# A change to a kernel

A Trainium2 kernel in raw Bass for eight cores. Each change is traced through the code before it is run; then its result is given, and at the end why.

## The inputs

From the reference program:

~~~python
D_MODEL = 1024
BATCH = 8
SEQ = 4096
DEPTH = 1
POOL_WIDTH = D_MODEL // 2
POOL_WINDOWS = (2, 4, 8, 16)
POOL_GROUPS = len(POOL_WINDOWS)
POOL_GROUP_DIM = POOL_WIDTH // POOL_GROUPS
HEAD_DIM = 64
ATTN_WIDTH = D_MODEL - POOL_WIDTH
ATTN_HEADS = ATTN_WIDTH // HEAD_DIM
MIX_WIDTH = POOL_WIDTH + ATTN_WIDTH
MOBA_BLOCK = 256
MOBA_TOPK = 3
Q_CHUNK = 128
ROPE_THETA = 10000.0
MEM_LEN = 256
XATTN_HEADS = 4
XATTN_HEAD_DIM = D_MODEL // XATTN_HEADS
D_FF = 2816
CONV_WIDTH = 3
EPS = 1e-6
def setup_inputs(seed: int = 0) -> dict:
    key = jax.random.key(seed)
    ks = jax.random.split(key, 24)
    f32 = jnp.float32
    def nrm(k, shape, scale):
        return jax.random.normal(k, shape, f32) * scale
    def gain(k, shape):
        return 1.0 + 0.1 * jax.random.normal(k, shape, f32)
    L = DEPTH
    return {
        'x': jax.random.normal(ks[0], (BATCH, SEQ, D_MODEL), f32),
        'mem': jax.random.normal(ks[1], (BATCH, MEM_LEN, D_MODEL), f32),
        'norm_mix_g': gain(ks[2], (L, D_MODEL)),
        'w_in': nrm(ks[3], (L, D_MODEL, POOL_WIDTH + 3 * ATTN_WIDTH), D_MODEL ** -0.5),
        'pool_w': nrm(ks[4], (L, POOL_GROUPS, POOL_GROUP_DIM, POOL_GROUP_DIM), POOL_GROUP_DIM ** -0.5),
        'pool_scale': gain(ks[5], (L, POOL_WIDTH)),
        'q_norm_g': gain(ks[6], (L, HEAD_DIM)),
        'k_norm_g': gain(ks[7], (L, HEAD_DIM)),
        'w_out': nrm(ks[8], (L, MIX_WIDTH, D_MODEL), MIX_WIDTH ** -0.5),
        'norm_xattn_g': gain(ks[9], (L, D_MODEL)),
        'norm_mem_g': gain(ks[10], (L, D_MODEL)),
        'w_xq': nrm(ks[11], (L, D_MODEL, D_MODEL), D_MODEL ** -0.5),
        'w_xkv': nrm(ks[12], (L, D_MODEL, 2 * D_MODEL), D_MODEL ** -0.5),
        'xq_norm_g': gain(ks[13], (L, XATTN_HEAD_DIM)),
        'xk_norm_g': gain(ks[14], (L, XATTN_HEAD_DIM)),
        'w_xo': nrm(ks[15], (L, D_MODEL, D_MODEL), D_MODEL ** -0.5),
        'norm_ffn_g': gain(ks[16], (L, D_MODEL)),
        'w_up': nrm(ks[17], (L, D_MODEL, 2 * D_FF), D_MODEL ** -0.5),
        'conv_w': nrm(ks[18], (L, CONV_WIDTH, 2 * D_FF), CONV_WIDTH ** -0.5),
        'conv_b': nrm(ks[19], (L, 2 * D_FF), 0.01),
        'w_down': nrm(ks[20], (L, D_FF, D_MODEL), D_FF ** -0.5),
    }
~~~

## The kernel

This version passes the check below. Parts that the changes do not touch are left out, as marked.

~~~python
from contextlib import ExitStack
import numpy as np
import concourse.bass as bass
import concourse.mybir as mybir
from concourse.bass_utils import run_bass_kernel_spmd
F32 = mybir.dt.float32
BF16 = mybir.dt.bfloat16
AF = mybir.ActivationFunctionType
ALU = mybir.AluOpType
P = 128
T = 512
NT = 8
S = 4096
D = 1024
KC = 8
# ... lines 16 to 22 left out
V_GMIX, V_GX, V_GMEM, V_GFFN, V_PSC, V_QG, V_KG, V_XQG, V_XKG, V_CW, V_CB, NV = 0, 8, 16, 24, 32, 36, 37, 38, 40, 42, 174, 218
# ... lines 24 to 32 left out
UNITS = [8 * (2 * a + 4) for a in range(NT)]
UNIT0 = [sum(UNITS[:a]) for a in range(NT + 1)]
MIXER = {0: ("u", 0), 3: ("pw", 0), 4: ("u", 1), 9: ("pw", 1), 10: ("u", 2), 17: ("pw", 2), 18: ("u", 3), 26: ("pw", 3)}
def ring_entries(i):
    mixer = [MIXER[k] for k in sorted(MIXER)] if i + 1 < NT else []
# ... lines 38 to 40 left out
    for n in range(2 * NC):
        if i + 1 < NT and n in MIXER:
# ... lines 43 to 45 left out
ENTRIES = [len(ring_entries(i)) for i in range(-1, NT)]
ENTRY0 = {i: sum(ENTRIES[:i + 1]) for i in range(-1, NT + 1)}
PIECES = {"u": (0, 4, 8), "gate": (0, 4, 8), "val": (0, 4, 8), "pw": (0, 1), "down": (0, 6, 12, 17, 22)}
def together(i):
    a = i + 1
    units = attention_units(a) if a < NT else []
    squares = list(range(KC)) if a + 1 < NT else []
# ... lines 53 to 65 left out
    def unit(m):
        if m >= 3 and m - 3 in begins:
            values(m - 3)
        order.append(("scores", m))
        if m >= 2 and m - 2 not in begins:
            values(m - 2)
    def values(m):
        order.append(("values", m))
        kind, h, kt = units[m]
        if kind == "single" and kt == 4 * a + 3:
            order.append(("end", h))
            if h % 2:
                later.extend([("rec", h - 1), ("rec", h), ("mix", h // 2)])
    for n, (e, k0, k1) in enumerate(pieces):
# ... lines 80 to 84 left out
        if m == len(units) and done < 0:
            if units:
                values(m - 2)
                values(m - 1)
# ... lines 89 to 117 left out
    if done < 0 and units:
        values(m - 2)
        values(m - 1)
    order += later
    order += [("square", c) for c in squares]
    if a + 1 < NT:
        order.append(("squares", 0))
    return units, entries, order
def build_program():
# ... lines 127 to 133 left out
    w_qk = din("w_qk", [8, P, 1024])
# ... lines 135 to 159 left out
    XT = sb("XT", [P, KC, T], F32)
    XS = sb("XS", [P, 4, T], F32)
    OST = sb("OST", [P, 2, T], F32)
    HT = sb("HT", [P, KC, T], BF16)
# ... lines 164 to 167 left out
    R_N = sb("R_N", [P, T], F32)
    R_1 = sb("R_1", [P, T], F32)
    SQX = sb("SQX", [P, 2, T], BF16)
    ACC = sb("ACC", [P, T], F32)
# ... lines 172 to 195 left out
    PL = bf(10288, 512)
# ... lines 197 to 224 left out
    def vcol(c):
        return VEC[:, c:c + 1]
    def sem(name):
        return es.enter_context(nc.semaphore(name))
    ld_sp, ld_cb, ld_pool, ld_mem, ld_cos, ld_sin, st_k = (
        sem(n) for n in ("ld_sp", "ld_cb", "ld_pool", "ld_mem", "ld_cos", "ld_sin", "st_k"))
    ld_x = [sem(f"ld_x{c}") for c in range(KC)]
    st_y = [sem(f"st_y{s}") for s in range(2)]
    ld_xs = [sem(f"ld_xs{s}") for s in range(4)]
    ld_k = [sem(f"ld_k{s}") for s in range(2)]
    ld_w = [sem(f"ld_w{s}") for s in range(SLOTS)]
    st_w = [sem(f"st_w{s}") for s in range(SLOTS)]
    pe_sm, pe_mk, pe_mv, pe_s1, pe_qk, pe_sa, pe_rot, pe_gate, pe_v, pe_bias, pe_u, pe_pw, pe_s, pe_o = (
        sem(n) for n in ("pe_sm", "pe_mk", "pe_mv", "pe_s1", "pe_qk", "pe_sa", "pe_rot", "pe_gate", "pe_v", "pe_bias",
                         "pe_u", "pe_pw", "pe_s", "pe_o"))
    pe_wo, pe_ss, pe_xq, pe_sx, pe_xs, pe_xd, pe_xo, pe_xw, pe_up, pe_dn = (
        sem(n) for n in ("pe_wo", "pe_ss", "pe_xq", "pe_sx", "pe_xs", "pe_xd", "pe_xo", "pe_xw", "pe_up", "pe_dn"))
    a_sm, a_rm, a_s1, a_rn1, a_sa, a_r2, a_xsb, a_v, a_bias, a_pt = (
        sem(n) for n in ("a_sm", "a_rm", "a_s1", "a_rn1", "a_sa", "a_r2", "a_xsb", "a_v", "a_bias", "a_pt"))
    a_ss, a_rn, a_sx, a_xr2, a_xpt, a_rden, a_conv, a_tanh = (
        sem(n) for n in ("a_ss", "a_rn", "a_sx", "a_xr2", "a_xpt", "a_rden", "a_conv", "a_tanh"))
    v_init, v_mh, v_mk, v_mv, v_ht1, v_t1, v_t2, v_fin, v_km, v_g, v_bb, v_pl, v_end, v_mix, a_end = (
        sem(n) for n in ("v_init", "v_mh", "v_mk", "v_mv", "v_ht1", "v_t1", "v_t2", "v_fin", "v_km", "v_g", "v_bb",
# ... lines 248 to 254 stand in the diff
        what = (key[0], key[2]) if len(key) == 3 else None
        again = what in kept
        place = None
        n = len(loads)
        if what and not again:
            place = kept[what] = len(kept)
            stores[n % SLOTS] += 1
        first[key] = n
        cols = src.shape[1]
        loads.append((kept_d[kept[what], :, 0:cols] if again else src, done, count, place, stores[n % SLOTS]))
    for i in range(-1, NT):
        a = i + 1
        if i >= 0:
# ... lines 268 to 279 stand in the diff
        if i < 0:
            for j in range(4):
                weight(("xkv", 4 + j), w_xkv[4 + j], pe_mv, 2 * j + 2)
        if i >= 0:
            for j in range(4):
                weight(("xo", i, j), w_xo[j], pe_xw, 8 * i + 2 * j + 2)
        for kind, g in ring_entries(i):
            if kind == "u":
                weight(("u", a, g), w_u[g], pe_u, 4 * a + g + 1)
            if kind == "gate":
                weight(("up", i, g), w_up[g], pe_up, 44 * i + 2 * g + 2)
            if kind == "down":
                for half in range(2):
                    weight(("down", i, 2 * g + half), w_dn[2 * g + half], pe_dn, 16 * i + 2 * g + half + 1)
    def w_slot(n):
        cols = loads[n][0].shape[1]
        return WR[:, n % SLOTS, 0:cols]
    def mask_no(a):
        return max(a - 2, 0)
    def sp_program(sp):
        sp.dma_start(out=VEC[:], in_=vecs_d).then_inc(ld_sp, 16)
        def stage(a, n):
            if n >= 4:
                if n < 12:
                    sp.wait_ge(g_sq, 8 * (a - 1) + n - 3)
                else:
                    sp.wait_ge(v_ht1, 8 * a + n - 11)
            elif a > 1:
# ... lines 308 to 314 left out
        def residual(i, oc):
            sp.dma_start(out=XT[:, oc, :], in_=xT[:, oc, i * T:(i + 1) * T]).then_inc(ld_x[oc], 16)
# ... lines 317 to 319 left out
        for i in range(-1, NT):
            a = i + 1
            if a < NT:
# ... lines 323 to 341 left out
            if a + 1 < NT:
# ... lines 343 to 345 left out
            for what, m in order:
# ... lines 347 to 351 left out
                elif what == "square":
                    stage(a + 1, m + 4)
                elif what == "empty" and entries[m][0] == "down":
                    oc = entries[m][1]
                    sp.wait_ge(v_empty, ENTRY0[i] + m + 1)
                    if i + 1 < NT:
                        residual(i + 1, oc)
                    sp.dma_start(out=yT[:, oc, i * T:(i + 1) * T], in_=OST[:, oc % 2, :]).then_inc(st_y[oc % 2], 16)
        for s in range(2):
            sp.wait_ge(st_y[s], 16 * 4 * NT)
    def pool_program(pool):
        pool.dma_start(out=CB[:], in_=cst_d).then_inc(ld_cb, 16)
        own_n = [0]
        def own(ins):
            ins.then_inc(g_own, 1)
            own_n[0] += 1
        def own_wait():
            pool.wait_ge(g_own, own_n[0])
        def load(n):
            if n >= len(loads):
                return
            if n >= SLOTS:
                _, done, count, place, upto = loads[n - SLOTS]
                pool.wait_ge(done, count)
                if place is not None:
                    pool.wait_ge(st_w[n % SLOTS], 16 * upto)
            pool.dma_start(out=w_slot(n), in_=loads[n][0]).then_inc(ld_w[n % SLOTS], 16)
        def store(n):
            if n < len(loads) and loads[n][3] is not None:
                pool.wait_ge(ld_w[n % SLOTS], 16 * (n // SLOTS + 1))
                pool.dma_start(out=kept_d[loads[n][3], :, 0:loads[n][0].shape[1]], in_=w_slot(n)).then_inc(st_w[n % SLOTS], 16)
# ... lines 383 to 388 stand in the diff
        def middle(i):
            a, main, ahead = i + 1, i >= 0, i + 1 < NT
            if main:
                for j in range(4):
                    refill("out", i, j)
# ... lines 394 to 411 stand in the diff
                rope_add(a, 7)
                refill("v", a, 1)
            if not main:
                for j in range(4):
                    refill("xkv", 4 + j)
# ... lines 417 to 422 stand in the diff
                pool.wait_ge(v_empty, ENTRY0[i] + ring_entries(i).index(("u", g)) + 1)
                own(pool.tensor_copy(UB[:, 0:16], UH[:, g, :]))
                own_wait()
            elif s == 1:
                own(pool.tensor_copy(UH[:, g, :], UB[:, 512:528]))
            else:
                n = s - 2
                src = (UB, SA, SBb, SA)[n]
                dst = (SA, SBb, SA, SBb)[n]
                sh, lo = 2 ** n, 2 ** (n + 1) - 1
                if n:
                    own_wait()
                ins = pool.tensor_tensor(dst[:, lo:528], src[:, lo:528], src[:, lo - sh:528 - sh], op=ALU.add)
                if n == g:
                    ins.then_inc(g_sum, 1)
                else:
                    own(ins)
        def square(a, c):
            pool.wait_ge(ld_xs[c % 4], 16 * ((16 * (a - 1) + c) // 4 + 1))
            x = XS[:, c % 4, :]
            if c == 0:
                pool.tensor_tensor(ACC[:], x, x, op=ALU.mult).then_inc(g_sq, 1)
                return
            own(pool.tensor_tensor(x, x, x, op=ALU.mult))
            own_wait()
            pool.wait_ge(g_sq, 8 * (a - 1) + c)
            if c < 7:
                pool.tensor_tensor(ACC[:], ACC[:], x, op=ALU.add).then_inc(g_sq, 1)
# ... lines 451 to 455 left out
            pool.tensor_tensor(SQX[:, 0, :], ACC[:], x, op=ALU.add).then_inc(g_sq, 1)
# ... lines 457 to 463 left out
        for i in range(-1, NT):
# ... lines 465 to 467 left out
            for what, m in order:
                if what == "empty":
                    kind, g = entries[m]
                    if kind == "u":
                        refill("u", a, g)
                    elif kind == "val":
                        refill("up", i, g)
                    elif kind == "down":
                        refill("down", i, 2 * g)
                        refill("down", i, 2 * g + 1)
                elif what == "gated":
                    pool.wait_ge(v_empty, ENTRY0[i] + entries.index(("val", m)) + 1)
                    pool.tensor_tensor(VL[m % 2], GA[m % 2], VL[m % 2], op=ALU.mult).then_inc(g_mul, 1)
                elif what == "sum":
                    sums(i, *m)
                elif what == "square":
                    square(a + 1, m)
    def pe_program(pe):
        pe.wait_ge(ld_cb, 16)
        def weights(*key):
# ... lines 488 to 493 stand in the diff
                               start=(k == 0), stop=(k == KC - 1))
            return mm
        def memory_squares():
            for c in range(KC):
                pe.wait_ge(a_sm, c + 1)
                pe.matmul(PSB[3][:, 0:256], ONES, SQM[:, c % 2, 0:256], start=(c == 0), stop=(c == 7)).then_inc(pe_sm, 1)
        def memory_keys(hd):
            wt = weights("xkv", hd)
            if hd == 0:
                pe.wait_ge(v_mh, 8)
            if hd >= 2:
                pe.wait_ge(v_mk, 2 * (hd - 2) + 2)
            for dc in range(2):
                project(2 * (hd % 2) + dc, wt, dc, HT, cols=256).then_inc(pe_mk, 1)
        def memory_key_squares(hd):
            pe.wait_ge(a_r2, 2 * hd + 7)
            for dc in range(2):
                pe.wait_ge(a_sm, 8 + 2 * hd + dc + 1)
                pe.matmul(PSB[B_SQ][:, 0:256], ONES, SQM[:, dc, 0:256], start=(dc == 0), stop=(dc == 1)).then_inc(pe_sm, 1)
        def memory_values():
            pe.wait_ge(v_mk, 8)
            for g in range(8):
# ... lines 516 to 518 left out
                for k in range(KC):
                    mm = pe.matmul(PSB[g % 4][:, 0:256], HT[:, k, (g % 2) * 128:(g % 2 + 1) * 128], wt[:, k, :],
# ... lines 521 to 528 left out
        def qk_project(a, n):
            wt = weights("qk", a, n)
            if n == 0:
                pe.wait_ge(a_rn1, 2 * a + 1)
                pe.wait_ge(v_ht1, 8 * a + 8)
            elif n == 1:
                pe.wait_ge(v_empty, ENTRY0[a - 1])
            else:
                pe.wait_ge(v_t1, 8 * a + n - 1)
            project(4 + n % 2, wt, 0, HT1).then_inc(pe_qk, 1)
        def qk_squares(a, n, main):
# ... lines 540 to 542 left out
            elif n >= 4 and main:
                pe.wait_ge(a_xr2, 8 * (a - 1) + 2 * (n - 4) + 1)
            elif n >= 4:
# ... lines 546 to 549 left out
        def qk_rotate(a, n):
            pe.wait_ge(a_xsb, 8 * a + n + 1)
            if n:
                pe.wait_ge(v_t2, 8 * a + n)
            pe.matmul(PSB[B_ROT], ROTM, XSB[:, n % 2, :], start=True, stop=True).then_inc(pe_rot, 1)
        def values(a, g, wt):
            s = g % 4
            if g < 2:
                pe.wait_ge(v_t1, 8 * a + 7 + g)
            else:
                pe.wait_ge(a_v, 8 * a + g - 1)
            for k in range(KC):
                mm = pe.matmul(PSB[4 + g % 2][:, 0:256], HT1[:, k, s * 128:(s + 1) * 128], wt[:, k, :], start=(k == 0),
                               stop=(k == KC - 1))
            mm.then_inc(pe_v, 1)
# ... lines 565 to 579 left out
                pe.wait_ge(a_bias, 8 * m + b - 1)
            for hl in range(4):
                h = 4 * (b % 2) + hl
                mm = pe.matmul(PSB[(5, 7)[b % 2]][0:80, hl * 128:(hl + 1) * 128], BB[:, 128 * ((b // 2) % 2) + 16 * h:128 * ((b // 2) % 2) + 16 * h + 80], IDENT,
                               start=True, stop=True)
            mm.then_inc(pe_bias, 1)
        def out_project(i, oc):
            if oc == 0:
                pe.wait_ge(v_mix, 4 * (i + 1))
                pe.wait_ge(a_pt, UNIT0[i + 1])
            if oc >= 3:
                pe.wait_ge(v_xadd, 16 * i + oc - 2)
            project(oc % 3, weights("out", i, oc // 2) if oc % 2 == 0 else
                    w_slot(first["out", i, oc // 2]).rearrange("p (k n) -> p k n", n=256), oc % 2, MIX).then_inc(pe_wo, 1)
        def xq_project(i, hd):
            wt = weights("xq", i, hd)
            if hd >= 2:
                pe.wait_ge(v_xqd, 8 * i + 2 * (hd - 2) + 2)
# ... lines 598 to 604 stand in the diff
        def xq_squares(i, hd, ahead):
            if ahead:
                pe.wait_ge(a_r2, 16 * (i + 1) + 2 * hd + 7)
            elif hd:
                pe.wait_ge(a_xr2, 8 * i + 2 * hd - 1)
            for dc in range(2):
                pe.wait_ge(a_sx, 8 * i + 2 * hd + dc + 1)
                pe.matmul(PSB[B_SQ], ONES, SQX[:, dc, :], start=(dc == 0), stop=(dc == 1)).then_inc(pe_sx, 1)
        def cross_scores(i, hd):
            pe.wait_ge(v_xqd, 8 * i + max(2 * hd + 2, 6))
            if hd:
                pe.wait_ge(a_xpt, 8 * i + 2 * hd)
            for mt in range(2):
                for dc in range(2):
                    mm = pe.matmul(PSB[mt], XK[:, hd * 2 + dc, mt * 128:(mt + 1) * 128], XQ[:, hd * 2 + dc, :],
                                   start=(dc == 0), stop=(dc == 1))
                mm.then_inc(pe_xs, 1)
        def cross_values(i, hd, ahead):
            pe.wait_ge(a_xpt, 8 * i + 2 * hd + 2)
            if hd == 0:
                pe.wait_ge(v_xqd, 8 * i + 8)
                if ahead:
# ... lines 627 to 652 left out
        def middle(i):
            a, main, ahead = i + 1, i >= 0, i + 1 < NT
            if main:
                for oc in range(8):
                    out_project(i, oc)
                    if oc >= 2:
                        added_squares(16 * i, oc - 2, 3)
            if not main:
                memory_squares()
            if ahead:
                qk_project(a, 0)
            if main:
                added_squares(16 * i, 6, 3)
                added_squares(16 * i, 7, 3)
            if ahead:
                qk_project(a, 1)
                qk_squares(a, 0, main)
                qk_rotate(a, 0)
                qk_project(a, 2)
                qk_squares(a, 1, main)
                qk_project(a, 3)
# ... lines 674 to 697 stand in the diff
                cross_scores(i, 1)
            if ahead:
                qk_rotate(a, 7)
                values(a, 2, wt)
                values(a, 3, wt)
            if main:
                cross_values(i, 0, ahead)
                cross_scores(i, 2)
            if ahead:
                wt = weights("v", a, 1)
                values(a, 4, wt)
                values(a, 5, wt)
            if main:
                cross_values(i, 1, ahead)
                cross_scores(i, 3)
            if ahead:
                values(a, 6, wt)
            if main:
                cross_values(i, 2, ahead)
            if ahead:
                values(a, 7, wt)
            if not main:
                memory_values()
            if main:
                cross_values(i, 3, ahead)
                for oc in range(8):
                    xo_project(i, oc)
                    if ahead and a >= 2:
# ... lines 726 to 730 left out
                    if oc >= 2:
                        if oc == 2 and ahead:
                            pe.wait_ge(a_v, 8 * a + 8)
                        added_squares(16 * i + 8, oc - 2, B_O)
        def stretch(i):
# ... lines 736 to 739 left out
            if a < NT:
# ... lines 741 to 747 left out
            for what, m in order:
# ... lines 749 to 771 left out
                elif what == "values":
# ... lines 773 to 777 left out
                    if kt == 0 and h == 0 and main:
                        pe.wait_ge(a_rn, 4 * i + 3)
# ... lines 780 to 790 left out
                elif what == "squares":
                    pe.wait_ge(v_end, 8 * (a + 1))
                    pe.wait_ge(a_end, 8 * (a + 1))
                    pe.wait_ge(g_sq, 8 * (a + 1))
                    pe.matmul(PSB[B_O], ONES, SQX[:, 0, :], start=True, stop=True).then_inc(pe_s1, 1)
                elif what == "mm":
# ... lines 797 to 808 left out
                    elif kind == "pw":
                        pe.wait_ge(v_pl, 4 * a + g + 1)
                        pe.matmul(PSB[bank], PW[:, g, :], PL, start=True, stop=True).then_inc(pe_pw, 1)
                    elif kind == "down":
                        for k in range(k0, k1):
                            if k % 11 == 0:
                                wt = weights("down", i, 2 * g + k // 11)
                            else:
                                wt = w_slot(first["down", i, 2 * g + k // 11]).rearrange("p (k n) -> p k n", n=128)
                            if g == 0 and k >= 18:
                                pe.wait_ge(v_act, NC * i + k + 1)
                            elif g == 0 and k == 0:
                                pe.wait_ge(v_act, NC * i + 18)
                            mm = pe.matmul(PSB[bank], wt[:, k % 11, :], ACTT[:, k, :], start=(k == 0), stop=(k == NC - 1))
                            if k % 11 == 10:
                                mm.then_inc(pe_dn, 1)
                    else:
                        if k0 == 0 and kind == "gate":
                            weights("up", i, g)
                        wt = w_slot(first["up", i, g]).rearrange("p (k n) -> p k n", n=256)
# ... lines 829 to 835 stand in the diff
                        if k1 == KC:
                            mm.then_inc(pe_up, 1)
        for c in range(KC):
            first_norm(c)
        for i in range(-1, NT):
            middle(i)
            if i < 0:
                pe.wait_ge(ld_pool, 16 * 3)
                pe.wait_ge(v_mv, 8)
            stretch(i)
    def act_program(act):
        act.wait_ge(ld_sp, 16)
        act.wait_ge(v_init, 1)
        def inverse_root(dst, acc, mean_of, done, count):
            act.activation(dst, acc, AF.Ln, bias=VEPS, scale=1.0 / mean_of).then_inc(done, 1)
            act.wait_ge(done, count + 1)
            act.activation(dst, dst, AF.Exp, scale=-0.5).then_inc(done, 1)
        def memory_norm():
# ... lines 854 to 859 left out
            inverse_root(R_N[:, 0:256], PSB[3][:, 0:256], float(D), a_rm, 0)
        def memory_key_squares(hd):
            for dc in range(2):
                act.wait_ge(pe_mk, 2 * hd + dc + 1)
                if hd:
                    act.wait_ge(pe_sm, 8 + 2 * (hd - 1) + dc + 1)
                act.activation(SQM[:, dc, 0:256], PSB[2 * (hd % 2) + dc][:, 0:256], AF.Square).then_inc(a_sm, 1)
        def memory_root(hd):
            act.wait_ge(pe_sm, 8 + 2 * hd + 2)
            if hd >= 2:
                act.wait_ge(v_mk, 2 * (hd - 2) + 2)
            inverse_root(R2x[hd % 2][:, 0:256], PSB[B_SQ][:, 0:256], 256.0, a_rm, 2 * hd + 2)
        def first_norm(c):
            act.wait_ge(ld_x[c], 16)
            if c >= 2:
                act.wait_ge(pe_s1, c - 1)
            act.activation(SQX[:, c % 2, :], XT[:, c, :], AF.Square).then_inc(a_s1, 1)
        def added_squares(i, n, oc):
            act.wait_ge(v_xadd, n + oc + 1)
            if n + oc >= 2:
                act.wait_ge(pe_ss, n + oc - 1)
# ... lines 881 to 887 stand in the diff
            if 8 * a + n >= 2:
                act.wait_ge(pe_sa, 8 * a + n - 1)
                act.wait_ge(pe_rot, 8 * a + n - 1)
            act.activation(SQA[:, n % 2, :], PSB[4 + n % 2], AF.Square).then_inc(a_sa, 1)
            act.activation(XSB[:, n % 2, :], PSB[4 + n % 2], AF.Copy, scale=vcol(V_KG if n < 4 else V_QG)).then_inc(a_xsb, 1)
        def qk_root(a, n):
            act.wait_ge(pe_sa, 8 * a + n + 1)
            if n >= 2:
                act.wait_ge(v_fin, 8 * a + n - 1)
            inverse_root(R2s[n % 2], PSB[B_SQ], 64.0, a_r2, 16 * a + 2 * n)
        def values(a, g):
            act.wait_ge(pe_v, 8 * a + g + 1)
            jj, s = g // 4, g % 4
            dst = VA[:, 4 * a + s, 2 * jj:2 * jj + 2, :].rearrange("p c (e d) -> p c e d", e=3)[:, :, 0:3:2, :]
            act.activation(dst, PSB[4 + g % 2][:, 0:256].rearrange("p (c e d) -> p c e d", c=2, e=2),
                           AF.Copy).then_inc(a_v, 1)
        def bias(a, b):
# ... lines 905 to 908 left out
        def xq_squares(i, hd):
            for dc in range(2):
                act.wait_ge(pe_xq, 8 * i + 2 * hd + dc + 1)
                if hd:
                    act.wait_ge(pe_sx, 8 * i + 2 * (hd - 1) + dc + 1)
                elif i + 1 < NT:
                    act.wait_ge(pe_s1, 9 + i)
                act.activation(SQX[:, dc, :], PSB[2 * (hd % 2) + dc], AF.Square).then_inc(a_sx, 1)
        def xq_root(i, hd):
            act.wait_ge(pe_sx, 8 * i + 2 * hd + 2)
            if hd >= 2:
                act.wait_ge(v_xqd, 8 * i + 2 * (hd - 2) + 2)
            inverse_root(R2x[hd % 2], PSB[B_SQ], 256.0, a_xr2, 8 * i + 2 * hd)
        def cross_scores(i, hd):
            for mt in range(2):
                n = 2 * hd + mt
                act.wait_ge(pe_xs, 8 * i + n + 1)
                if hd >= 2:
                    act.wait_ge(pe_xo, 8 * i + 2 * (hd - 2) + 2)
                act.activation(PT[:, n % 4, :], PSB[mt], AF.Exp, scale=1.0 / 16.0).then_inc(a_xpt, 1)
# ... lines 929 to 935 left out
        def middle(i):
            a, main, ahead = i + 1, i >= 0, i + 1 < NT
            if ahead:
# ... lines 939 to 942 left out
            if main:
                for oc in range(8):
                    added_squares(i, 16 * i, oc)
            else:
                memory_norm()
            if ahead:
                if main:
                    act.wait_ge(v_pl, 4 * a)
                    act.wait_ge(v_act, NC * i)
                qk(a, 0)
            if main:
                norm(i, 0, 3)
            if ahead:
                qk(a, 1)
                qk_root(a, 0)
                qk(a, 2)
                qk_root(a, 1)
# ... lines 960 to 980 stand in the diff
                cross_scores(i, 1)
            if ahead:
                values(a, 2)
                values(a, 3)
            if main:
                cross_root(i, 0)
                cross_scores(i, 2)
            if ahead:
                values(a, 4)
                values(a, 5)
            if main:
                cross_root(i, 1)
                cross_scores(i, 3)
            if ahead:
                values(a, 6)
            if main:
                cross_root(i, 2)
            if ahead:
                values(a, 7)
            if main:
                cross_root(i, 3)
                for oc in range(8):
                    if oc >= 4 and ahead and a >= 2:
# ... lines 1004 to 1008 left out
                norm(i, 1, B_O)
        def stretch(i):
# ... lines 1011 to 1013 left out
            if a < NT:
                act.wait_ge(v_fin, 8 * (a + 1))
            for what, m in order:
# ... lines 1017 to 1024 left out
                elif what == "end":
# ... lines 1026 to 1030 left out
                elif what == "empty" and entries[m][0] in ("gate", "val"):
# ... lines 1032 to 1039 left out
                    act.activation(dst, pp, AF.Identity, bias=vcol(V_CB + ch), scale=vcol(V_CW + ch * 3 + 2))
                    act.activation(ZZ[:, ch, :], pp[:, T - 2:T], AF.Copy).then_inc(a_conv, 1)
                elif what == "gated":
# ... lines 1043 to 1048 left out
        for i in range(-1, NT):
            middle(i)
            stretch(i)
    def dve_program(dve):
        own_n = [0]
        def own(ins):
            ins.then_inc(v_own, 1)
            own_n[0] += 1
        def own_wait():
            dve.wait_ge(v_own, own_n[0])
# ... lines 1059 to 1065 left out
        dve.tensor_scalar(VEC[:, V_CW + 66:V_CW + 132], VEC[:, V_CW + 66:V_CW + 132], 0.5, None, op0=ALU.mult)
        dve.tensor_scalar(VEC[:, V_CB + 22:V_CB + 44], VEC[:, V_CB + 22:V_CB + 44], 0.5, None, op0=ALU.mult)
        dve.memset(EPSV[:], EPS).then_inc(v_init, 1)
        dve.wait_ge(v_init, 1)
        def memory_norm():
            dve.wait_ge(a_rm, 2)
            for c in range(KC):
                dve.scalar_tensor_tensor(HT[:, c, 0:256], MTF[:, c, :], vcol(V_GMEM + c), R_N[:, 0:256], op0=ALU.mult,
                                         op1=ALU.mult).then_inc(v_mh, 1)
        def memory_keys(hd):
            dve.wait_ge(a_rm, 2 * hd + 4)
            for dc in range(2):
                dve.scalar_tensor_tensor(XK[:, 2 * hd + dc, :], PSB[2 * (hd % 2) + dc][:, 0:256], vcol(V_XKG + dc),
                                         R2x[hd % 2][:, 0:256], op0=ALU.mult, op1=ALU.mult).then_inc(v_mk, 1)
# ... lines 1080 to 1083 left out
        def first_norm(a, c):
# ... lines 1085 to 1090 left out
            dve.scalar_tensor_tensor(HT1[:, c, :], XS[:, c % 4, :] if a else XT[:, c, :], vcol(V_GMIX + c), R_1[:], op0=ALU.mult,
                                     op1=ALU.mult).then_inc(v_ht1, 1)
        def norm(i, which, chunks):
            for c in chunks:
                if c == 0:
                    dve.wait_ge(a_rn, 4 * i + 2 * which + 2)
                dve.scalar_tensor_tensor(HT[:, c, :], XT[:, c, :], vcol((V_GFFN if which else V_GX) + c), R_N[:],
                                         op0=ALU.mult, op1=ALU.mult).then_inc(v_ht, 1)
        def add(i, which, oc):
            if which == 0:
                dve.wait_ge(ld_x[oc], 16 * (i + 1))
            dve.wait_ge(pe_xw if which else pe_wo, 8 * i + oc + 1)
            dve.tensor_tensor(XT[:, oc, :], PSB[oc % 3], XT[:, oc, :], op=ALU.add).then_inc(v_xadd, 1)
        def t1(a, n):
            if n == 0:
                dve.wait_ge(ld_cos, 16 * (a + 1))
                dve.wait_ge(ld_sin, 16 * (a + 1))
            dve.wait_ge(a_xsb, 8 * a + n + 1)
            if n >= 2:
                dve.wait_ge(v_fin, 8 * a + n - 1)
            dve.scalar_tensor_tensor(T1s[n % 2], PSB[4 + n % 2], vcol(V_KG if n < 4 else V_QG), COS, op0=ALU.mult,
                                     op1=ALU.mult).then_inc(v_t1, 1)
        def t2(a, n):
            dve.wait_ge(pe_rot, 8 * a + n + 1)
            dve.tensor_tensor(T2s[n % 2], PSB[B_ROT], SIN, op=ALU.mult).then_inc(v_t2, 1)
        def fin(a, n):
            T1, R2 = T1s[n % 2], R2s[n % 2]
            dve.wait_ge(g_add, 8 * a + n + 1)
# ... lines 1119 to 1123 left out
            for par in range(2):
                if n < 4:
                    x, z = 256 * par, 256 * par + 256
                    last = dve.scalar_tensor_tensor(KN[:, n, x:z], T1[:, x:z], 1.0, R2[:, x:z], op0=ALU.mult, op1=ALU.mult,
                                                    accum_out=KMF[:, n, par:par + 1])
                else:
                    h, lo, hi = 2 * (n % 4) + par, 64 * par, 64 * par + 64
                    last = dve.tensor_tensor(QTA[0:64, h, :], T1[lo:hi, :], R2[lo:hi, :], op=ALU.mult)
# ... lines 1132 to 1136 left out
        def masks(a, s):
# ... lines 1138 to 1141 left out
            if s == 0:
                dve.wait_ge(pe_gate, 4 * m + 4)
                own(dve.memset(G_, -1e30))
                own_wait()
# ... lines 1146 to 1152 left out
            own(last)
            own_wait()
# ... lines 1155 to 1157 left out
                              op=ALU.is_lt).then_inc(v_bb, 1)
        def xqd(i, hd):
            dve.wait_ge(a_xr2, 8 * i + 2 * hd + 2)
            for dc in range(2):
                dve.scalar_tensor_tensor(XQ[:, 2 * hd + dc, :], PSB[2 * (hd % 2) + dc], vcol(V_XQG + dc), R2x[hd % 2],
                                         op0=ALU.mult, op1=ALU.mult).then_inc(v_xqd, 1)
        def xod(i, hd):
            dve.wait_ge(a_rden, 8 * i + 2 * hd + 2)
            if hd == 0 and i + 1 < NT:
                dve.wait_ge(st_k, 64 * (i + 2))
            for dch in range(2):
                dve.wait_ge(pe_xo, 8 * i + 2 * hd + dch + 1)
                dve.tensor_tensor(XO[:, 2 * hd + dch, :], PSB[(3, 7)[dch]], RDEN, op=ALU.mult).then_inc(v_xod, 1)
        def middle(i):
            a, main, ahead = i + 1, i >= 0, i + 1 < NT
            for c in range(KC):
                if ahead:
                    first_norm(a, c)
# ... lines 1176 to 1189 stand in the diff
            t1(a, 0)
            if main:
                norm(i, 0, (0, 1))
            t1(a, 1)
            t2(a, 0)
            if main:
                norm(i, 0, (2, 3))
# ... lines 1197 to 1214 stand in the diff
                    key_means(a)
            t2(a, 7)
            fin(a, 7)
            if not main:
                memory_values()
            if main:
                for hd in range(4):
                    xod(i, hd)
                for oc in range(8):
# ... lines 1224 to 1230 stand in the diff
            u0, e0 = UNIT0[a], ENTRY0[i]
            def emptied(e):
                kind, g = entries[e]
                pp = PSB[5 + e % 3]
                if kind == "u":
                    dve.wait_ge(pe_u, 4 * a + g + 1)
                    if g:
                        dve.wait_ge(v_pl, 4 * a + g)
                        dve.wait_ge(g_sum, 4 * a + g)
                    dve.tensor_copy(UB[:, 16:528], pp).then_inc(v_empty, 1)
                elif kind == "pw":
                    dve.wait_ge(pe_pw, 4 * a + g + 1)
                    if g == 0 and main:
                        dve.wait_ge(pe_wo, 8 * (i + 1))
                    dve.tensor_scalar(MIX[:, g, :], pp, vcol(V_PSC + g), None, op0=ALU.mult).then_inc(v_empty, 1)
                elif kind == "down":
                    dve.wait_ge(pe_dn, 16 * i + 2 * g + 2)
                    if 8 * i + g >= 2:
                        dve.wait_ge(st_y[g % 2], 16 * (4 * i + g // 2))
                    dve.tensor_tensor(OST[:, g % 2, :], pp, XT[:, g, :], op=ALU.add).then_inc(v_empty, 1)
                else:
# ... lines 1252 to 1255 left out
                    own(dve.scalar_tensor_tensor(A[:, 1:T], pp[:, 0:T - 1], vcol(V_CW + ch * 3 + 1), A[:, 1:T], op0=ALU.mult,
                                                 op1=ALU.add))
                    own_wait()
                    own(dve.scalar_tensor_tensor(A[:, 2:T], pp[:, 0:T - 2], vcol(V_CW + ch * 3), A[:, 2:T], op0=ALU.mult,
# ... lines 1260 to 1263 left out
            def carry():
                cw = VEC[:, V_CW:V_CW + 132].rearrange("p (c j) -> p c j", j=3)
                dve.wait_ge(v_empty, e0 + entries.index(("val", NC - 1)) + 1)
                own(dve.tensor_tensor(ZT[:, 0, :], ZZ[:, :, 0], cw[:, :, 0], op=ALU.mult))
                own(dve.tensor_tensor(ZT[:, 1, :], ZZ[:, :, 1], cw[:, :, 1], op=ALU.mult))
                own_wait()
                own(dve.tensor_tensor(ZC[:, :, 0], ZT[:, 0, :], ZT[:, 1, :], op=ALU.add))
                own(dve.tensor_tensor(ZC[:, :, 1], ZZ[:, :, 1], cw[:, :, 0], op=ALU.mult))
                own_wait()
            def pooled(g):
                w = 2 ** (g + 1)
                src = (SA, SBb, SA, SBb)[g]
                dve.wait_ge(g_sum, 4 * a + g + 1)
                if g:
                    dve.wait_ge(pe_pw, 4 * a + g)
                last = dve.scalar_tensor_tensor(PL, src[:, 16:528], 1.0 / w, UB[:, 16:528], op0=ALU.mult, op1=ALU.subtract)
                if a == 0:
                    own(last)
                    if g == 0:
                        dve.wait_ge(ld_sp, 32)
                    own(dve.tensor_tensor(TMP16, src[:, 16:32], INVC[:, g * 16:(g + 1) * 16], op=ALU.mult))
                    own_wait()
                    last = dve.tensor_tensor(PL[:, 0:16], TMP16, UB[:, 16:32], op=ALU.subtract)
                last.then_inc(v_pl, 1)
            for what, m in order:
                if what == "empty":
                    emptied(m)
                elif what == "act":
                    dve.wait_ge(a_tanh, NC * i + m + 1)
                    dve.wait_ge(g_mul, NC * i + m + 1)
                    dve.scalar_tensor_tensor(ACTT[:, m, :], TH, 1.0, VL[m % 2], op0=ALU.add,
                                             op1=ALU.mult).then_inc(v_act, 1)
                elif what == "pooled":
                    pooled(m)
                elif what == "end":
# ... lines 1299 to 1303 left out
                elif what == "rec":
# ... lines 1305 to 1307 left out
                    own(dve.reciprocal(DN[:, x:z], DN[:, x:z]))
                elif what == "mix":
                    own_wait()
                    dve.wait_ge(v_end, 8 * a + 2 * m + 2)
                    dve.tensor_tensor(MIX[:, 4 + m, :], OC, DN, op=ALU.mult).then_inc(v_mix, 1)
        for i in range(-1, NT):
# ... lines 1314 to 1356 left out
def kernel(x, mem, norm_mix_g, w_in, pool_w, pool_scale, q_norm_g, k_norm_g, w_out,
# ... lines 1358 to 1365 left out
    vecs[:, V_GX:V_GX + 8] = f(norm_xattn_g)[0].reshape(8, P).T
    vecs[:, V_GMEM:V_GMEM + 8] = f(norm_mem_g)[0].reshape(8, P).T
    vecs[:, V_GFFN:V_GFFN + 8] = f(norm_ffn_g)[0].reshape(8, P).T
# ... lines 1369 to 1384 left out
    shared = {
        "w_v": slabs(f(w_in)[0][:, 1536:]), "w_u": thin(f(w_in)[0][:, 0:512]),
        "w_qk": thin(np.concatenate([f(w_in)[0][:, 1024:1536], f(w_in)[0][:, 512:1024]], axis=1)), "w_out": slabs(f(w_out)[0]), "w_xq": slabs(f(w_xq)[0]), "w_xkv": slabs(f(w_xkv)[0]),
# ... lines 1388 to 1399 left out
~~~

## The check

Each version is built for the chip and then run in the instruction-level simulator with its race detector on. The run must end, and the outputs must be finite and agree with the reference within bounds. A version can fail by a data race, a semaphore race, a deadlock, NaN or inf, wrong values, a read of memory that it has not written, or a refusal by the build. The simulator fills memory that was never written with NaN and refuses most reads of bytes that still belong to an earlier tile. The race detector takes semaphore waits and drains, with what follows from them, as order. Queue order serves between TensorE's matmuls and transposes, except in the row-tile case below; on another engine it does not order a compute instruction's write after an earlier compute instruction's read, whatever the distance. It also counts as data races, when nothing orders them, two engines on one PSUM bank and 32-partition quadrant, reads included; two matmuls from different row tiles of one tiling mode into one bank and quadrant; and two Pool instructions in which different Q7 cores both read or both write the same 16 partitions, the cores being counted from each operand's start partition. A wait on an engine's compute instruction covers its earlier compute instructions. Most reads of SBUF or PSUM bytes last written under another tensor's name are refused, padding included.

## Change 1, to the kernel above

~~~diff
--- before.py
+++ after.py
@@ -248,7 +248,7 @@
                          "v_pl", "v_end", "v_mix", "a_end"))
     v_xadd, v_ht, v_xqd, v_xod, v_empty, v_act, v_own = (
         sem(n) for n in ("v_xadd", "v_ht", "v_xqd", "v_xod", "v_empty", "v_act", "v_own"))
-    g_add, g_sum, g_mul, g_sq, g_own = (sem(n) for n in ("g_add", "g_sum", "g_mul", "g_sq", "g_own"))
+    g_add, g_sum, g_mul, g_sq, g_ht, g_own = (sem(n) for n in ("g_add", "g_sum", "g_mul", "g_sq", "g_ht", "g_own"))
     loads, first, kept = [], {}, {}
     stores = [0] * SLOTS
     def weight(key, src, done, count):
@@ -268,12 +268,12 @@
             for j in range(4):
                 weight(("out", i, j), w_out[j], pe_wo, 8 * i + 2 * j + 2)
         for n in range(8):
+            if a < NT:
+                weight(("qk", a, n), w_qk[n], pe_qk, 8 * a + n + 1)
             if i >= 0 and n >= 4:
                 weight(("xq", i, n - 4), w_xq[n - 4], pe_xq, 8 * i + 2 * (n - 4) + 2)
             if i < 0 and n >= 4:
                 weight(("xkv", n - 4), w_xkv[n - 4], pe_mk, 2 * (n - 4) + 2)
-            if a < NT:
-                weight(("qk", a, n), w_qk[n], pe_qk, 8 * a + n + 1)
         if a < NT:
             for j in range(2):
                 weight(("v", a, j), w_v[j], pe_v, 8 * a + 4 * j + 4)
@@ -383,6 +383,15 @@
         def refill(*key):
             load(first[key] + SLOTS)
             store(first[key] + 2)
+        def norm(i, which):
+            pool.wait_ge(a_rn, 4 * i + 2 * which + 2)
+            for c in (6, 7):
+                if c == 7:
+                    pool.wait_ge(g_ht, 4 * i + 2 * which + 1)
+                own(pool.tensor_tensor(ACC[:], XT[:, c, :], R_N[:], op=ALU.mult))
+                own_wait()
+                pool.tensor_scalar(HT[:, c, :], ACC[:], vcol((V_GFFN if which else V_GX) + c), None,
+                                   op0=ALU.mult).then_inc(g_ht, 1)
         def rope_add(a, n):
             pool.wait_ge(v_t2, 8 * a + n + 1)
             pool.tensor_tensor(T1s[n % 2], T1s[n % 2], T2s[n % 2], op=ALU.add).then_inc(g_add, 1)
@@ -394,18 +403,20 @@
             for n in range(4):
                 if ahead:
                     refill("qk", a, n)
-                    if n == 2:
-                        rope_add(a, 0)
+                if main and n == 0:
+                    norm(i, 0)
+                if ahead and n == 2:
+                    rope_add(a, 0)
             if ahead:
                 rope_add(a, 1)
             for n in range(4, 8):
+                if ahead:
+                    refill("qk", a, n)
+                    rope_add(a, n - 2)
                 if main:
                     refill("xq", i, n - 4)
                 else:
                     refill("xkv", n - 4)
-                if ahead:
-                    rope_add(a, n - 2)
-                    refill("qk", a, n)
             if ahead:
                 rope_add(a, 6)
                 refill("v", a, 0)
@@ -417,6 +428,7 @@
             if main:
                 for j in range(4):
                     refill("xo", i, j)
+                norm(i, 1)
         def sums(i, g, s):
             a = i + 1
             if s == 0:
@@ -488,6 +500,11 @@
             n = first[key]
             pe.wait_ge(ld_w[n % SLOTS], 16 * (n // SLOTS + 1))
             return w_slot(n).rearrange("p (k n) -> p k n", n=128 if key[0] in ("u", "qk", "down") else 256)
+        def normed(i, which, k):
+            if k < 6:
+                pe.wait_ge(v_ht, 12 * i + 6 * which + k + 1)
+            else:
+                pe.wait_ge(g_ht, 4 * i + 2 * which + k - 5)
         def project(bank, wt, cc, src, k0=0, k1=KC, cols=T):
             for k in range(k0, k1):
                 mm = pe.matmul(PSB[bank][:, 0:cols], wt[:, k, cc * 128:(cc + 1) * 128], src[:, k, 0:cols],
@@ -598,7 +615,7 @@
             for dc in range(2):
                 for k in range(KC):
                     if hd == 0 and dc == 0:
-                        pe.wait_ge(v_ht, 16 * i + k + 1)
+                        normed(i, 0, k)
                     mm = pe.matmul(PSB[2 * (hd % 2) + dc], wt[:, k, dc * 128:(dc + 1) * 128], HT[:, k, :], start=(k == 0),
                                    stop=(k == KC - 1))
                 mm.then_inc(pe_xq, 1)
@@ -674,24 +691,29 @@
                 qk_rotate(a, 1)
                 qk_squares(a, 2, main)
             for hd in range(4):
+                if ahead:
+                    qk_project(a, hd + 4)
+                    qk_rotate(a, hd + 2)
+                if main and hd:
+                    xq_squares(i, hd - 1, ahead)
+                elif hd:
+                    memory_key_squares(hd - 1)
                 if main:
                     xq_project(i, hd)
                 else:
                     memory_keys(hd)
                 if ahead:
-                    qk_rotate(a, hd + 2)
                     qk_squares(a, hd + 3, main)
-                    qk_project(a, hd + 4)
-                if main:
-                    xq_squares(i, hd, ahead)
-                else:
-                    memory_key_squares(hd)
-            if main:
-                cross_scores(i, 0)
             if ahead:
                 qk_rotate(a, 6)
                 wt = weights("v", a, 0)
                 values(a, 0, wt)
+            if main:
+                xq_squares(i, 3, ahead)
+                cross_scores(i, 0)
+            else:
+                memory_key_squares(3)
+            if ahead:
                 values(a, 1, wt)
                 qk_squares(a, 7, main)
             if main:
@@ -829,7 +851,7 @@
                         cc = 0 if kind == "gate" else 1
                         if kind == "gate" and g == 0:
                             for k in range(k0, k1):
-                                pe.wait_ge(v_ht, 16 * i + 8 + k + 1)
+                                normed(i, 1, k)
                                 mm = project(bank, wt, cc, HT, k, k + 1)
                         else:
                             mm = project(bank, wt, cc, HT, k0, k1)
@@ -881,7 +903,8 @@
             act.activation(SQM[:, oc % 2, :], XT[:, oc, :], AF.Square).then_inc(a_ss, 1)
         def norm(i, which, bank):
             act.wait_ge(pe_ss, 16 * i + 8 * which + 8)
-            act.wait_ge(v_ht, 16 * i + 8 * which)
+            act.wait_ge(v_ht, 12 * i + 6 * which)
+            act.wait_ge(g_ht, 4 * i + 2 * which)
             inverse_root(R_N[:], PSB[bank], float(D), a_rn, 4 * i + 2 * which)
         def qk(a, n):
             act.wait_ge(pe_qk, 8 * a + n + 1)
@@ -960,21 +983,26 @@
                 qk(a, 3)
                 qk_root(a, 2)
             for hd in range(4):
+                if ahead:
+                    qk(a, hd + 4)
+                if main and hd:
+                    xq_root(i, hd - 1)
+                elif hd:
+                    memory_root(hd - 1)
                 if main:
                     xq_squares(i, hd)
                 else:
                     memory_key_squares(hd)
                 if ahead:
                     qk_root(a, hd + 3)
-                    qk(a, hd + 4)
-                if main:
-                    xq_root(i, hd)
-                else:
-                    memory_root(hd)
-            if main:
+            if ahead:
+                values(a, 0)
+            if main:
+                xq_root(i, 3)
                 cross_scores(i, 0)
-            if ahead:
-                values(a, 0)
+            else:
+                memory_root(3)
+            if ahead:
                 values(a, 1)
                 qk_root(a, 7)
             if main:
@@ -1176,14 +1204,14 @@
                 if main:
                     add(i, 0, c)
             if not ahead:
-                norm(i, 0, range(8))
+                norm(i, 0, range(6))
                 for hd in range(4):
                     xqd(i, hd)
                 for hd in range(4):
                     xod(i, hd)
                 for oc in range(8):
                     add(i, 1, oc)
-                norm(i, 1, range(8))
+                norm(i, 1, range(6))
                 return
             if not main:
                 memory_norm()
@@ -1197,18 +1225,18 @@
             fin(a, 0)
             t1(a, 2)
             if main:
-                norm(i, 0, (4, 5, 6, 7))
+                norm(i, 0, (4, 5))
             t2(a, 1)
             fin(a, 1)
             t1(a, 3)
             t2(a, 2)
             fin(a, 2)
             for hd in range(4):
+                t1(a, hd + 4)
                 if main:
                     xqd(i, hd)
                 else:
                     memory_keys(hd)
-                t1(a, hd + 4)
                 t2(a, hd + 3)
                 fin(a, hd + 3)
                 if hd == 0:
@@ -1224,7 +1252,7 @@
                     add(i, 1, oc)
                     if a >= 2 and 1 <= oc < 5:
                         masks(a, oc - 1)
-                norm(i, 1, range(8))
+                norm(i, 1, range(6))
         def stretch(i):
             a, main = i + 1, i >= 0
             units, entries, order = together(i)
~~~

### Trace

1. Hunks in diff order.
 - Semaphore list: `g_ht` is added.
 - Weight list: `qk n` now precedes `xq n-4` / `xkv n-4`.
 - Pool `norm`: reads XT chunks 6 and 7, R_N and VEC; writes ACC and HT chunks 6 and 7; increments g_own and g_ht.
 - Pool `middle`: `norm(i, 0)` after `refill("qk", a, 0)`; the n = 4..7 refills are reordered; `norm(i, 1)` comes at the end.
 - PE: `normed` replaces the two v_ht waits; `qk_project`, `qk_rotate` and `xq_squares` move (banks 0-5, B_ROT, B_SQ).
 - ACT: `norm` waits change; `qk`, the roots and `values(a, 0)` move (SQX, R2x, R2s, XSB, SQA).
 - DVE: `norm` covers 6 chunks; `t1(a, hd + 4)` precedes `xqd` / `memory_keys`.

2. Semaphore arithmetic. DVE gives v_ht 6 per norm and 12 per tile. `normed` waits for `12 * i + 6 * which + k + 1`, so i=0 which=0 k=5 asks 6, i=3 which=1 k=0 asks 43, and i=7 which=1 k=5 asks 96, the total over 8 tiles. Pool gives g_ht 2 per norm. k=6 asks `4 * i + 2 * which + 1` and k=7 one more; the last is 28+2+2 = 32, the total. ACT's `12 * i + 6 * which` and `4 * i + 2 * which` are the totals before the norm at hand. All printed users are converted. Every g_ht increment comes from Pool, and c=7 waits for c=6's, so no other increment can meet a wait.

3. Legality of Pool `norm`. Operands are XT, R_N, ACC (F32), HT (BF16) and VEC, all SBUF, partitions 0-127. The Trainium skill's PSUM page bars GpSimd from PSUM, and none is touched. All starts are at partition 0, so each Q7 core stays on its own 16 partitions. VEC comes from `ld_sp`; Pool does not wait for it directly, but ACT waited on `ld_sp` and `v_init` before producing a_rn. Closed by `pool.wait_ge(a_rn, ...)`.

4. Reads of XT and R_N. `inverse_root` gives a_rn base+1 (Ln) and base+2 (Exp); Pool waits for base+2, so R_N is final. Are XT chunks 6 and 7 final? ACT squares each after v_xadd, PE sums all eight into pe_ss, and Ln waits for `pe_ss >= 16 * i + 8 * which + 8`. Both chunks' adds precede a_rn.
 The next R_N write waits for g_ht, whose tensor_scalar follows the tensor_tensor reading R_N through `own_wait`. The next XT write after which=0 is `add(i, 1, 6)`, behind pe_xw, behind PE's xq wait for g_ht 4i+2. After which=1 it is `residual(i+1, oc)`, behind `v_empty` of a down entry, behind PE's gate 0 and g_ht 4i+4. Ordered.

5. Writes to HT. Could PE still be reading chunk 6? For which=0 the earlier readers are the gate/val matmuls of stretch(i-1), or memory_keys and memory_values at i=0; PE issues them before the squares giving pe_ss 16i+8. For which=1 they are the xq matmuls, before pe_ss 16i+16. Matmuls complete in program order, as the Trainium skill's TensorE page states, so a_rn covers the readers.

6. ACC, now shared by `norm` and `square`. Inside `norm`: the c=6 product is written, `own_wait`, tensor_scalar reads, c=7 waits for g_ht before overwriting. Read after write and write after read are both waited.
 From `square` to `norm(i, 0)`: the last read of ACC in stretch(i-1) raises g_sq to 8(i+1). PE's `squares` entry waits for that before middle(i), hence before pe_ss and a_rn. At i=7 there are no squares in stretch(6); those of stretch(5) precede likewise.
 From `norm(i, 1)` to `square(a+1, 0)`: that square waits only for ld_xs, and Pool queue order does not order a write after a read. But between them lie `sums`, whose `s == 0` branch has an `own_wait` on a later Pool instruction, and `gated`, waiting for a val entry behind g_ht 4i+4. The printed append puts squares last; lines that might emit some earlier are left out. With the appended order the wait covers the read.

7. Weight order. New list per tile: out 0-3, qk 0-3, qk4, xq0, qk5, xq1, qk6, xq2, qk7, xq3, v0, v1, xo. Pool refills follow it exactly, and PE consumes qk(hd+4) then xq(hd). At i=-1 xkv takes xq's place, again in agreement. Slot order and store order stay consistent.

8. Does `norm(i, 0)` block Pool in a cycle? It follows a wait for pe_qk 8a+1. a_rn needs PE's added squares 6 and 7, just after qk_project(a, 0), and ACT's qk(a, 0). Neither needs a rope_add or a weight past qk 0, already fetched. DVE's adds also precede. Pool resumes before any needed g_add. `norm(i, 1)` waits for a_rn 4i+4; the PE lines emitting the last two squares are left out, but DVE and ACT need nothing from Pool before it in the printed middle, and PE's first `values` waits for a_rn 4i+3. No printed cycle.

9. The hd loop, main and ahead, by hand.
 hd=0: PE qk4 needs t1(2); rotate 2 needs t2(1); both precede DVE's loop. ACT qk(4) needs pe_sa and pe_rot 8a+3, which are square 2 and rotate 2. DVE t1(4) needs a_xsb 8a+5 and fin(2). xqd(0) then waits for xq_root(0), now in ACT's hd=1.
 Does DVE stuck at xqd(0) starve hd=1? PE qk5 needs v_t1 8a+4 = t1(3); rotate 3 needs v_t2 8a+3 = t2(2). Both are done. xq_squares(0) needs a_sx and Ln of qk_root(3), both in ACT's hd=0. ACT qk(5) needs pe_sa and pe_rot 8a+4, done. Root 0 runs; DVE goes on to t2(3), and fin(3) gets g_add 8a+4 from Pool's n=5.
 hd=2: qk6 needs t1(4), rotate 4 needs t2(3), xq_project(2) needs xqd(0): all earlier.
 hd=3: qk7 needs t1(5), issued before xqd(1); rotate 5 needs t2(4); xq_project(3) needs xqd(1). xqd(2) gets root 2 from ACT's hd=3.
 Tail: rotate 6 needs t2(5); values 0 needs t1(6); ACT does values 0, root 3, cross_scores 0. DVE at xqd(3) is released by root 3. cross_scores(0) asks v_xqd 8i+6, which is xqd(2). values 1 needs t1(7), before xqd(3). No cycle.

10. B_SQ. PE order is sq3, xs0, sq4, xs1, sq5, xs2, sq6, xs3, sq7; ACT's roots are r3, xr0, r4, xr1, r5, xr2, r6, xr3, r7. xq_squares(hd) waits for a_r2 16a+2hd+7 = Ln of r(hd+3); qk_squares(n) for a_xr2 8i+2(n-4)+1 = Ln of xr(n-4). Each write follows the previous read.

11. Other reused buffers. T1s[n%2] is rewritten by t1(hd+4) after fin(hd+2), one DVE iteration earlier, by v_fin. Bank 4 for values 0: t1(6) is waited for and itself follows ACT's a_xsb. SQX: ACT xq_squares(hd) waits for pe_sx of hd-1, now issued by PE before xq_project(hd).

12. Edges. i=-1: memory_root(0) gives a_rm 4 for DVE memory_keys(0), and memory_keys(2) waits for v_mk 2, reached in hd=1. i=7: PE xs(hd-1), xq(hd) against ACT root(hd-1), squares(hd); the final xs(3) meets root(3). `norm(7, 0)` runs outside `if ahead`. Both ends run out.

13. Forecast: no fault follows from the printed lines. The riskiest new access is Pool's reuse of ACC, closed inside `norm` by its g_ht wait and toward `square` by the `own_wait` in `sums` and PE's g_sq wait. Left-out placement of squares and of the last added squares leaves some doubt. A pass is expected.

Verdict before the run: it passes the check (chance of passing: 85 in 100).

### Result

The version passed the check. It also gave the right result on a Trainium2 chip.

## Why change 1 passed

A near version failed with a data race:

~~~text
RaceCondition: Single-core race (core 0)
WRITE(ACC) without proper synchronization with prior op READ(ACC) which is Pool instruction #101, but this WRITE is only synchronized with Pool instructions through #100.
Prior Instruction I-888 :  PL TensorScalarPtr out=[dt.bfloat16@HT_set+3072:[[4096, 128], [1, 512]]] in=[dt.float32@ACC_set:[[512, 128], [1, 512]], dt.float32@VEC_set+14:[[218, 128], [1, 1]]] op0=AluOpType.mult reverse0=False op1=AluOpType.bypass reverse1=False apply_transpose=False is_tensor_scalar_addr=False is_scalar_tensor_tensor=False is_tensor_tensor_scan=False negate_second_output=False  update:S[g_ht]++1
[cut]
~~~

From that version to this one:

~~~diff
--- before.py
+++ after.py
@@ -387,4 +387,6 @@
             pool.wait_ge(a_rn, 4 * i + 2 * which + 2)
             for c in (6, 7):
+                if c == 7:
+                    pool.wait_ge(g_ht, 4 * i + 2 * which + 1)
                 own(pool.tensor_tensor(ACC[:], XT[:, c, :], R_N[:], op=ALU.mult))
                 own_wait()
~~~

The most fragile place is Pool's new `norm`, which sends two chunks through one scratch buffer, ACC. For c=6 the `tensor_scalar` reads ACC; for c=7 the `tensor_tensor` overwrites it. Both run on Pool, and the check states that queue order on such an engine does not order a write after an earlier read.

`own_wait()` stands between the product and its reader, so it covers the `tensor_tensor` only. The reader raises g_ht, not g_own. What holds the c=7 write back is `if c == 7:` with `pool.wait_ge(g_ht, 4 * i + 2 * which + 1)`: at i=0, which=0 that is 1, reached only when the c=6 `tensor_scalar` has completed.

The near version lacks exactly those two lines. Its message names a WRITE(ACC) against Pool instruction #101, synchronized only through #100. The prior instruction printed is a multiply reading `ACC_set` and VEC at offset 14 (`V_GX` + 6), writing HT at element offset 3072, with `update:S[g_ht]++1`. Offset 3072 in bf16 rows of 512 is chunk 6, so it is the c=6 `tensor_scalar`; the overwriting instruction is the c=7 product, the next write of ACC on Pool and the only one that `own_wait()` leaves ordered through the c=6 product alone. The rule is the check's own statement.

The other risks, R_N, XT and HT, close through a_rn, pe_ss and g_ht.

The trace in hindsight. The forecast was right. Step 6 decided it: inside `norm`, "c=7 waits for g_ht before overwriting" is the ordering whose removal gave the near version's race. Steps 2, 4 and 5 recount correctly: 12 and 2 per tile or norm, totals 96 and 32, and the pe_ss wait covers both XT chunks.

Step 8's "need nothing from Pool before it" is too broad as worded: `fin` waits for g_add and ACT's `norm` for g_ht, but Pool raises those counts before `norm(i, 1)`, so its conclusion stands. Step 8 leaned on left-out lines for the last added squares, and step 6 on the left-out placement of squares in the order; the pass settles both for the simulated schedule.

To carry over. When work moves to Pool and sends successive chunks through one scratch buffer, check that a wait or an explicit drain, or what follows from them, orders each overwrite after the previous chunk's reader, since a wait on its producer does not cover that read.
